# A change to a kernel

A Trainium2 kernel in raw Bass. Each change is traced through the code before it is run; then its result is given, and at the end why.

## The inputs

From the reference program:

~~~python
D_MODEL = 1024
BATCH = 1
SEQ = 256
DEPTH = 2
DEC_BATCH = 8
DEC_SEQ = 4
PAST_LEN = 2048
PAGE_SIZE = 128
N_AB_LAYERS = (DEPTH + 1) // 2
N_C_LAYERS = DEPTH // 2
H_A = 8
N_A = 64
C_A = H_A * N_A
W_LORA = 64
A_LORA = 64
G_LORA = 128
A_SHIFT_COLS = 3 * C_A + W_LORA + A_LORA + G_LORA
RWKV_GN_EPS = 64e-5
H_B = 4
DK_B = 128
DV_B = 128
C_B = H_B * DV_B
RET_CHUNK = 128
ROPE_THETA = 10000.0
RET_GN_EPS = 1e-5
AB_COLS = A_SHIFT_COLS + 2 * H_B * DK_B + 2 * C_B
H_C = 8
DK_C = 128
DV_C = 128
C_C = H_C * DV_C
CONV_W = 4
GDN_CHUNK = 64
N_QKV_C = 2 * H_C * DK_C + C_C
C_COLS = N_QKV_C + 2 * H_C + C_C
D_FF = 2816
LN_EPS = 1e-5
DEEPNORM_ALPHA = (2 * DEPTH) ** 0.25
DEEPNORM_BETA = (8 * DEPTH) ** -0.25
kernel_name = 'rwkv7_retnet_gdn_macaron_deepnorm_step'
~~~

The reference program's inputs, by name, type and shape:

~~~text
x_prompt: float32 [1, 256, 1024]
x_sample: float32 [8, 4, 1024]
state_rwkv_shift: float32 [1, 8, 1792]
state_rwkv: float32 [1, 8, 8, 64, 64]
state_ret: float32 [1, 8, 4, 128, 128]
state_gdn_conv: float32 [1, 8, 3, 3072]
state_gdn: float32 [1, 8, 8, 128, 128]
ln_g: float32 [2, 3, 1024]
ln_b: float32 [2, 3, 1024]
ffn_w_gate: float32 [2, 2, 1024, 2816]
ffn_w_up: float32 [2, 2, 1024, 2816]
ffn_w_down: float32 [2, 2, 2816, 1024]
ab_w_in: float32 [1, 1024, 3840]
ab_w_out: float32 [1, 1024, 1024]
rwkv_mu: float32 [1, 1792]
rwkv_w0: float32 [1, 512]
rwkv_w2: float32 [1, 64, 512]
rwkv_a0: float32 [1, 512]
rwkv_a2: float32 [1, 64, 512]
rwkv_g2: float32 [1, 128, 512]
rwkv_k_k: float32 [1, 512]
rwkv_k_a: float32 [1, 512]
rwkv_r_k: float32 [1, 8, 64]
rwkv_gn_g: float32 [1, 512]
rwkv_gn_b: float32 [1, 512]
ret_gn_g: float32 [1, 512]
ret_gn_b: float32 [1, 512]
gdn_w_in: float32 [1, 1024, 4112]
gdn_conv_w: float32 [1, 4, 3072]
gdn_A_log: float32 [1, 8]
gdn_dt_bias: float32 [1, 8]
gdn_norm_g: float32 [1, 128]
gdn_w_out: float32 [1, 1024, 1024]
~~~

## The kernel

This version passes the check below. Parts that the changes do not touch are left out, as marked.

~~~python
from contextlib import ExitStack
import numpy as np
import concourse.bass as bass
from concourse import mybir
F32 = mybir.dt.float32
F32R = mybir.dt.float32r
ALU = mybir.AluOpType
ACT = mybir.ActivationFunctionType
P = 128
D = 1024
DT = D // P
SEQ, DB, DS = 256, 8, 4
NS = DB * DS
T = SEQ + NS
F = 2816
FT = F // P
ALPHA = 4.0 ** 0.25
# ... lines 18 to 21 left out
LEVELS = 6
# ... lines 23 to 31 left out
RAW, SPL = 4, 2
# ... lines 33 to 42 left out
WARM = 16
ZA_ORDER = [12, 13, 4, 5, 6, 7, 0, 1, 2, 3, 8, 9, 10, 11]
ZPW = 1 + SEQ + DB * 5
def layout_constants():
# ... lines 47 to 67 left out
    first = np.zeros(T, bool)
    first[0:SEQ:CH] = True
    first[SEQ::DS] = True
    allc["scan"] = np.tile(np.where(first, 0.0, 1.0)[None], (P, 1))
# ... lines 72 to 98 left out
    for group in (allc, ab, gd):
        at, parts = 0, []
        for k, v in group.items():
# ... lines 102 to 109 left out
PCOLS = {}
_at = 0
for _n, _w in (("ln_g", 48), ("ln_b", 48), ("mu", ZA), ("w0", 4), ("a0", 4), ("kk", 4), ("ka", 4), ("rk", 4),
               ("gng", 4), ("gnb", 4), ("rgg", 4), ("rgb", 4), ("conv", 4 * QKV), ("ng", 1), ("alog", 1),
               ("dtb", 1)):
# ... lines 115 to 120 stand in the diff
    jobs = []
    def norm(n):
        jobs.extend([("mean", n), ("var", n)])
    def invert(tag):
        for l in range(1, LEVELS):
# ... lines 126 to 189 left out
def bank_of(key):
    return JOBS[key] % JOB_BANKS
def uses_before(key):
    return JOBS[key] // JOB_BANKS
def stage_table():
    table, unit, uses = {}, 0, [0, 0, 0, 0]
    for name, kind, n in STAGES:
        table[name] = (kind, n, unit, list(uses))
        for k in range(n):
            if kind != "down" or k % 2 == 0:
# ... lines 200 to 202 left out
TABLE, UNITS, _ = stage_table()
FIRST_UNIT = {}
for _name, (_kind, _n, _u, _) in TABLE.items():
# ... lines 206 to 209 left out
for _name, _kind, _n in STAGES:
    if _kind == "down":
# ... lines 212 to 214 left out
        W1_ROW[_name] = _a
        _a += _n
N_W1, N_W2 = _a, _b
PHASES = ["ffn0", "norm0", "ab0", "norm1", "ffn1", "norm2", "ffn2", "norm3", "gdn0", "norm4", "ffn3", "norm5"]
PHASE_STAGES = {ph: ([f"up{ph[3]}", f"down{ph[3]}"] if ph[:3] == "ffn" else []) for ph in PHASES}
# ... lines 220 to 225 stand in the diff
M_COLS = 25728
A_Z, A_KT, A_BATCH = 0, 0, 1152
A_A, A_CUM, A_EIN, A_EE = 4736, 5888, 7040, 8192
A_LD, A_KK, A_TB, A_GATE = 9344, 10496, 11648, 12800
A_NAT, A_XK, A_GT, A_H, A_S, A_PC, A_LC, A_SH = 13952, 18560, 21632, 22656, 23680, 24704, 24752, 24880
# ... lines 231 to 236 left out
def delta_kernel(nc, a):
    ctx = ExitStack()
    with ctx:
        def sb(name, cols, dt=F32):
            return ctx.enter_context(nc.sbuf_tensor(name, [P] + list(cols), dt))
        _sems = {}
        def sem(name):
            if name not in _sems:
                _sems[name] = ctx.enter_context(nc.semaphore(name))
            return _sems[name]
        raw = [sb(f"raw{i}", [UW2]) for i in range(RAW)]
        whi = [sb(f"whi{i}", [UW2], F32R) for i in range(SPL)]
# ... lines 249 to 257 stand in the diff
        cst = sb("cst", [CONST_ALL.shape[1]])
        mixc = sb("mixc", [3240])
        par = sb("par", [NPAR])
# ... lines 261 to 268 stand in the diff
        gemm = [ctx.enter_context(nc.psum_tensor(f"gemm{i}", [P, 512], F32)) for i in range(4)]
        jobb = [ctx.enter_context(nc.psum_tensor(f"job{i}", [P, 512], F32)) for i in range(JOB_BANKS)]
        raw_in = [sem(f"raw_in{i}") for i in range(RAW)]
        hi_ready, lo_ready = sem("hi_ready"), sem("lo_ready")
        unit_done = sem("unit_done")
        bank_free = [sem(f"bank_free{i}") for i in range(4)]
        filled = [sem(f"filled{i}") for i in range(JOB_BANKS)]
        drained = [sem(f"drained{i}") for i in range(JOB_BANKS)]
        x_hi, x_lo = sem("x_hi"), [sem("x_lo_even"), sem("x_lo_odd")]
        hid_hi, hid_lo = sem("hid_hi"), sem("hid_lo")
        def C(name, rows=slice(0, P)):
            at, w = CAT[name]
            src = mixc if name in MIX_NAMES else cst
            return src[rows, at:at + w]
        def pc(name, i=0, rows=slice(0, P)):
            at, _ = PCOLS[name]
            return par[rows, at + i:at + i + 1]
        def m(at, *dims, rows=slice(0, P)):
            n = int(np.prod(dims))
            ap = M[rows, at:at + n]
            names = "abcd"[:len(dims)]
            if len(dims) == 1:
                return ap
            return ap.rearrange("p (" + " ".join(names) + ") -> p " + " ".join(names),
                                **dict(zip(names, dims)))
        def full(key):
            return filled[bank_of(key)], uses_before(key) + 1
        def empty(key):
            return drained[bank_of(key)], uses_before(key)
        def out(key):
            return drained[bank_of(key)], uses_before(key) + 1
        def stage_read(eng, stage):
            kind, n, u0, use = TABLE[stage]
            for b in range(4):
                mine = sum(1 for k in range(n) if k % 4 == b and (kind != "down" or k % 2 == 0))
                if mine:
                    eng.wait_ge(bank_free[b], use[b] + mine)
        def wait_count(eng, s, count):
            if not isinstance(count, int) or count > 0:
                eng.wait_ge(s, count)
        def low_parts(eng, ops, version, first, src):
            for d in range(first, DT, 2):
                eng.wait_ge(x_hi, DT * version + d + 1)
                ops.tensor_tensor(xlo[:, d, :], src(d), xhi[:, d, :].bitcast(F32), ALU.subtract
                                  ).then_inc(x_lo[first], 1)
        def bc(ap, dim, n):
            v = ap.unsqueeze(dim)
            shape = list(v.shape)
            shape[dim] = n
            return v.to_broadcast(shape)
        def units(eng, n, body, peel=False, loop=True):
            loops = max((n - 2) // 4, 0) if loop else 0
            first = 1 if peel and loops else 0
            for j in range(4 * first):
                body(0, j)
            if loops > first:
                with eng.Fori(first, loops) as i:
                    for j in range(4):
                        body(i, j)
            for k in range(4 * loops, n):
                body(k // 4, k % 4)
# ... lines 330 to 376 left out
        def ab_tensor(pe, env):
            start, stage = env["start"], env["stage"]
            def fin(ins, key):
                ins.then_inc(filled[bank_of(key)], 1)
# ... lines 381 to 385 left out
            def behind(k):
# ... lines 387 to 608 left out
            def behind_zb(k):
# ... lines 610 to 612 left out
                elif 2 <= k <= 9:
                    t = k - 2
                    pe.wait_ge(bank_free[t % 4], zb_use[t % 4] + t // 4 + 1)
# ... lines 616 to 626 left out
                elif k == 13:
                    pe.wait_ge(bank_free[3], zb_use[3] + 3)
                    for b in range(3):
                        pe.wait_ge(bank_free[b], zb_use[b] + 3)
# ... lines 631 to 691 left out
        def invert_tensor(pe, start, fin, tag, tm, tt, ym, am):
            for l in range(1, LEVELS):
                last = l == LEVELS - 1
# ... lines 695 to 720 left out
        def ab_scalar(act, env):
# ... lines 722 to 724 left out
            def copy(key, dst, src, scale=1.0):
                nc.scalar.activation(dst, src, ACT.Copy, scale=scale).then_inc(drained[bank_of(key)], 1)
            def rows_in(i, j, u0, use):
# ... lines 728 to 731 left out
                act.wait_ge(unit_done, u0 + k + 1)
                nc.scalar.activation(a_zp[:, t, 1:1 + SEQ], gemm[j][:, 0:SEQ], ACT.Copy)
                nc.scalar.activation(a_zp[:, t, 1 + SEQ:ZPW].rearrange("p (b s) -> p b s", s=5)[:, :, 1:5],
                                     gemm[j][:, SEQ:T].rearrange("p (b s) -> p b s", s=DS), ACT.Copy
                                     ).then_inc(bank_free[j], 1)
# ... lines 737 to 740 left out
                elif k in (4, 5, 6):
                    name, dst, bias = (("lora_w", a_ld, "w0"), ("lora_a", a_a, "a0"), ("gate", a_gate, None))[k - 4]
                    for t in range(4):
                        act.wait_ge(*full((name, t)))
                        src = jb((name, t), T)
                        if bias:
                            nc.scalar.activation(dst[:, t, :], src, ACT.Sigmoid, bias=pc(bias, t)
                                                 ).then_inc(drained[bank_of((name, t))], 1)
# ... lines 749 to 753 left out
                elif k == 10:
                    nc.scalar.activation(m(A_TB, 1152), m(A_TB, 1152), ACT.Exp, scale=-0.5).then_inc(sem("knorm"), 1)
# ... lines 756 to 762 left out
            nc.scalar.activation(m(A_CUM, 1152), m(A_CUM, 1152), ACT.Exp, scale=-1.0).then_inc(sem("ecum"), 1)
# ... lines 764 to 807 left out
            def between_zb(i, j, u0, use):
                k = 4 * i + j
                if k >= 12:
                    act.wait_ge(unit_done, u0 + k + 1)
                    nc.scalar.activation(b_z[:, k, :], gemm[j][:, 0:T], ACT.Silu).then_inc(bank_free[j], 1)
                if k == 1:
                    for t in range(4):
                        key = ("gnv", t)
                        act.wait_ge(*full(key))
                        nc.scalar.activation(a_rs[:, t, :], jb(key, T), ACT.Ln, bias=C("eps")[:, 2:3], scale=1.0 / 64
                                             ).then_inc(drained[bank_of(key)], 1)
                elif k == 2:
                    act.wait_ge(*out(("gnv", 3)))
                    nc.scalar.activation(a_rs, a_rs, ACT.Exp, scale=-0.5).then_inc(sem("gn_rstd"), 1)
# ... lines 822 to 845 left out
            def ret_ln(h):
                key = ("rgv", h)
                act.wait_ge(*full(key))
                nc.scalar.activation(b_rt[:, h, :], jb(key, T), ACT.Ln, bias=C("eps")[:, 3:4], scale=1.0 / P
                                     ).then_inc(drained[bank_of(key)], 1)
# ... lines 851 to 854 left out
            nc.scalar.activation(r[:, 0:1152], r[:, 0:1152], ACT.Exp, scale=-0.5).then_inc(sem("rg_rstd"), 1)
            act.wait_ge(sem("y_rwkv"), 1)
            for d in range(DT):
# ... lines 858 to 860 left out
                nc.scalar.activation(xhi[:, d, :], src, ACT.Copy).then_inc(x_hi, 1)
            env["stage"]("abo", env["idle"])
        def invert_scalar(act, tag, ym):
            for l in range(1, LEVELS):
                for j in range(2):
                    for c in range(2):
                        key = ("Y", tag, j, c, l)
                        act.wait_ge(*full(key))
                        nc.scalar.activation(ym[j][half(c)], jobb[bank_of(key)][half(c)].rearrange(
                            "p (h t) -> p h t", h=8), ACT.Copy).then_inc(drained[bank_of(key)], 1)
# ... lines 871 to 1143 left out
        def invert_vector(dve, tag, tm, tt):
            for l in range(1, LEVELS):
                last = l == LEVELS - 1
# ... lines 1147 to 1293 left out
        def gdn_tensor(pe, env):
            start, stage = env["start"], env["stage"]
# ... lines 1296 to 1511 left out
        def gdn_scalar(act, env):
# ... lines 1513 to 1515 left out
            def done(ins, key):
                ins.then_inc(drained[bank_of(key)], 1)
            def copy(key, dst, src, scale=1.0):
                done(nc.scalar.activation(dst, src, ACT.Copy, scale=scale), key)
            def beta(i, j, u0, use):
                act.wait_ge(unit_done, u0 + 1)
                act.wait_ge(sem("const_gd_in"), 16)
                nc.scalar.activation(rows_b, gemm[0][0:HC, 0:T], ACT.Sigmoid)
                nc.scalar.activation(rows_g, gemm[0][R32, 0:T], ACT.Identity, bias=pc("dtb", 0, R32)
                                     ).then_inc(bank_free[0], 1)
            def conv_out(k, slot):
                act.wait_ge(sem("conv"), k * 4 + 4)
                nc.scalar.activation(g_c[:, k, 0:SEQ], g_acc[:, slot, 0:SEQ], ACT.Silu)
                nc.scalar.activation(g_c[:, k, SEQ:T].rearrange("p (b s) -> p b s", s=DS), acc_sample(slot),
                                     ACT.Silu).then_inc(sem("conv_out"), 1)
            def conv_in(k0, behind):
                def consume(i, j, u0, use):
                    k = i * 4 + (k0 + j)
                    act.wait_ge(unit_done, i * 4 + (u0 + j + 1))
                    nc.scalar.activation(g_raw[:, k, 3:3 + SEQ], gemm[j][:, 0:SEQ], ACT.Copy)
                    nc.scalar.activation(g_raw[:, k, 3 + SEQ:PADW].rearrange("p (b s) -> p b s", s=7)[:, :, 3:7],
                                         gemm[j][:, SEQ:T].rearrange("p (b s) -> p b s", s=DS), ACT.Copy
                                         ).then_inc(bank_free[j], 1)
# ... lines 1539 to 1554 left out
            def gate(i, j, u0, use):
                k = 4 * i + j
                act.wait_ge(unit_done, u0 + k + 1)
                nc.scalar.activation(g_zg[:, k, :], gemm[j][:, 0:T], ACT.Copy).then_inc(bank_free[j], 1)
# ... lines 1559 to 1561 left out
                elif k in (2, 3):
                    act.wait_ge(sem("qk_ln"), k - 1)
                    nc.scalar.activation(g_l2[k - 2], g_l2[k - 2], ACT.Exp, scale=-0.5).then_inc(sem("qk_root"), 1)
                elif k == 4:
                    act.wait_ge(sem("g_diff"), 2)
                    for dif in (*g_ym, q_e):
                        nc.scalar.activation(dif, dif, ACT.Exp, scale=-1.0).then_inc(sem("g_dexp"), 1)
# ... lines 1569 to 1582 left out
            def logs(n):
# ... lines 1584 to 1586 left out
                done(nc.scalar.activation(dst, jb(key, w).rearrange("p (h t) -> p h t", h=HC), ACT.Ln,
                                          bias=C("eps")[:, 4:5], scale=1.0 / P), key)
# ... lines 1589 to 1593 left out
            nc.scalar.activation(rows_e, rows_e, ACT.Ln, bias=C("eps", R32)[:, 5:6]).then_inc(sem("soft"), 1)
# ... lines 1595 to 1604 left out
            nc.scalar.activation(g_zg, g_zg, ACT.Silu).then_inc(sem("gated"), 1)
# ... lines 1606 to 1610 left out
            for l in range(1, LEVELS):
# ... lines 1612 to 1620 left out
                elif l == 3:
                    key = ("dsvk", 0)
                    act.wait_ge(*full(key))
                    for n, (dst, col) in enumerate(((q_xv, 0), (q_kd, 2))):
                        for g in range(2):
                            at = (2 * n + g) * P
                            ins = nc.scalar.activation(dst[:, g, :], jb(key)[:, at:at + P], ACT.Copy,
                                                       scale=q_tok[:, col, g:g + 1])
# ... lines 1629 to 1667 left out
            nc.scalar.activation(g_rms, g_rms, ACT.Exp, scale=-0.5).then_inc(sem("rms"), 1)
            act.wait_ge(sem("gdn_s_stored0"), 64)
            for d in range(DT):
                act.wait_ge(sem("y_gdn"), d // 4 + 1)
                nc.scalar.activation(xhi[:, d, :], g_c[:, 16 + d, :], ACT.Copy).then_inc(x_hi, 1)
# ... lines 1673 to 1676 left out
        def gdn_vector(dve, env):
# ... lines 1678 to 1681 left out
            def read(ins, key):
                ins.then_inc(drained[bank_of(key)], 1)
            def none(i, j, u0, use):
                pass
            def conv(k0, behind):
                def consume(i, j, u0, use):
                    k = i * 4 + (k0 + j)
                    dve.wait_ge(bank_free[j], i + (use[j] + 1))
# ... lines 1690 to 1722 left out
            for lo, hi, n in ((0, SEQ, CH), (SEQ, T, DS)):
                a_ = rows_g[:, lo:hi].rearrange("p (c s) -> p c s", s=n)
                o_ = rows_e[:, lo:hi].rearrange("p (c s) -> p c s", s=n)
                V.tensor_tensor(o_, a_[:, :, n - 1:n].to_broadcast([HC, (hi - lo) // n, n]), a_,
                                ALU.subtract).then_inc(sem("rows"), 1)
            dve.wait_ge(sem("rows"), 2)
            for n, src in enumerate((rows_b, rows_g, rows_e)):
                rows = slice(0, HC) if n == 0 else R32
                own = C("sel8", rows).rearrange("p (h c) -> p h c", h=HC)[:, :, 0:NS]
                V.tensor_tensor(q_rows[n], bc(src[:, J2], 1, HC), own, ALU.mult).then_inc(sem("rows4"), 1)
# ... lines 1733 to 1747 left out
            def between(i, j, u0, use):
                k = 4 * i + j
                if k == 1:
# ... lines 1751 to 1757 left out
                    for g in range(2):
                        V.tensor_scalar(q_a[:, g, :].rearrange("p (h t) -> p h t", h=4), g_gb[:, hs(g), J2],
                                        q_tok[:, 1, g:g + 1], None, ALU.subtract).then_inc(sem("g_sub"), 1)
# ... lines 1761 to 1815 left out
            def by_sequence(g):
# ... lines 1817 to 1820 left out
                V.tensor_tensor(q_um, bc(q_u[:, g, :], 1, DB), bc(C("seqs"), 2, P), ALU.mult).then_inc(sem("q_um"), 1)
# ... lines 1822 to 1828 left out
            def gate(n):
# ... lines 1830 to 1832 left out
                dve.wait_ge(sem("gated"), 1)
# ... lines 1834 to 1838 left out
            for l in range(1, LEVELS):
# ... lines 1840 to 1853 left out
                for j in range(2):
# ... lines 1855 to 1859 left out
                    else:
                        V.tensor_tensor(g_tm4[:, 2 * j:2 * j + 2], g_tm4[:, 2 * j:2 * j + 2],
                                        bc(g_tok[:, 0, 2 * j:2 * j + 2, :], 3, CH), ALU.mult).then_inc(sem("g_tb"), 1)
# ... lines 1863 to 1908 left out
        def gdn_pool(pool, env):
# ... lines 1910 to 1929 left out
            for j in range(2):
                pool.wait_ge(sem("g_dexp"), j + 1)
                G.tensor_tensor(g_lt4[:, 2 * j:2 * j + 2], m(G_BATCH + 3072, 4, 4, CH)[:, 2 * j:2 * j + 2],
                                bc(g_tok[:, 0, 2 * j:2 * j + 2, :], 3, CH), ALU.mult).then_inc(sem("g_weighed"), 1)
# ... lines 1934 to 1936 left out
            G.tensor_tensor(q_aq, q_e, bc(C("up4b"), 1, 2), ALU.mult).then_inc(sem("q_up"), 1)
# ... lines 1938 to 1966 left out
            for h in range(4):
                G.tensor_tensor(g_s0[h], g_s0[h], bc(g_egc[:, h, 4:12], 2, P), ALU.mult).then_inc(sem("s0_scaled"), 1)
# ... lines 1969 to 1972 left out
            for ck in range(1, 4):
                for e in range(2):
                    pool.wait_ge(*out(("dKV", ck - 1, e)))
                    pool.wait_ge(*full(("dO", ck - 1, e)))
                    G.tensor_tensor(g_s[ck % 2][:, e], g_s[(ck + 1) % 2][:, e], bc(g_egc[:, e::2, ck], 2, P), ALU.mult
# ... lines 1978 to 1982 left out
            for h in range(4, 8):
                G.tensor_tensor(g_s0[h], g_s0[h], bc(g_egc[:, h, 4:12], 2, P), ALU.mult).then_inc(sem("s0_scaled"), 1)
# ... lines 1985 to 1994 left out
        block = ctx.enter_context(nc.Block())
        phases = PHASES
        @block.sync
        def _(sp):
            for st in [s for ph in phases for s in PHASE_STAGES[ph]]:
                kind, n, u0, _ = TABLE[st]
                src, row, w = (a["w2"], W2_ROW[st], UW2) if kind == "down" else (a["w1"], W1_ROW[st], UW1)
                def load(i, j, u0=u0, src=src, row=row, w=w):
                    sp.wait_ge(lo_ready, i * 4 + (u0 + j - RAW + 1))
                    slot = (u0 + j) % RAW
                    sp.dma_start(raw[slot][:, 0:w], src[i * 4 + (row + j)]).then_inc(raw_in[slot], 16)
                if u0 == 0:
                    for j in range(4):
                        sp.dma_start(raw[j][:, 0:w], src[row + j]).then_inc(raw_in[j], 16)
                    with sp.Fori(1, n // 4) as i:
                        for j in range(4):
                            sp.wait_ge(lo_ready, i * 4 + (j - RAW + 1))
                            sp.dma_start(raw[j][:, 0:w], src[i * 4 + (row + j)]).then_inc(raw_in[j], 16)
                else:
# ... lines 2014 to 2020 stand in the diff
            return UW2 if FIRST_UNIT[unit][1] == "down" else UW1
        def last_unit():
            st = [s for ph in phases for s in PHASE_STAGES[ph]][-1]
            return TABLE[st][2] + TABLE[st][1]
        def next_width(u0, kind, i, j):
            if not isinstance(i, int):
                return UW2 if kind == "down" else UW1
            u = u0 + 4 * i + j + 2
            return width(u) if u < last_unit() else 0
        def left_to_norm(name, i, j):
            return name in NORM_STAGE.values() and isinstance(i, int) and 4 * i + j == TABLE[name][1] - 1
        def second_unit(n):
            u = TABLE[NORM_STAGE[n]][2] + TABLE[NORM_STAGE[n]][1] + 1
            return u if u < last_unit() else None
        def split_hi(act, i, c, w):
            act.wait_ge(raw_in[c % RAW], (i + (c // 4 + 1)) * 16)
            if c >= SPL:
                act.wait_ge(unit_done, i * 4 + (c - SPL + 1))
            nc.scalar.activation(whi[c % SPL][:, 0:w], raw[c % RAW][:, 0:w], ACT.Copy).then_inc(hi_ready, 1)
        def split_lo(dve, i, c, w):
            dve.wait_ge(hi_ready, i * 4 + (c + 1))
            nc.vector.tensor_tensor(wlo[c % SPL][:, 0:w], raw[c % RAW][:, 0:w],
                                    whi[c % SPL][:, 0:w].bitcast(F32), ALU.subtract).then_inc(lo_ready, 1)
        @block.tensor
        def _(pe):
            at = [0]
            def start(key):
                assert JOBS[key] == at[0], (key, at[0])
# ... lines 2049 to 2056 stand in the diff
                    if kind == "down":
                        bank, parts, f0 = gemm[j - j % 2], 11, 11 * (j % 2)
# ... lines 2059 to 2066 stand in the diff
                        wait_count(pe, bank_free[j], i + use[j])
                    for q in range(parts):
                        w = slice(q * P, (q + 1) * P)
                        first = q == 0 and f0 == 0
# ... lines 2071 to 2092 stand in the diff
                bank = start(("mean", n))
                pe.wait_ge(sem("summed"), n + 1)
                pe.matmul(bank[:, 0:T], C("mean"), xsum[:], start=True, stop=False)
# ... lines 2096 to 2101 stand in the diff
                    mm = pe.matmul(bank[:, 0:T], C("mean"), x[:, d, :], start=(d == 0), stop=(d == DT - 1))
                mm.then_inc(filled[bank_of(("var", n))], 1)
                keep_warm(n)
            env = dict(start=start, stage=stage)
# ... lines 2106 to 2112 stand in the diff
                elif kind == "ab":
                    ab_tensor(pe, env)
                elif kind == "gdn":
                    gdn_tensor(pe, env)
        @block.scalar
        def _(act):
            chain = [0]
            def link(ins):
                chain[0] += 1
                ins.then_inc(sem("act_chain"), 1)
                act.wait_ge(sem("act_chain"), chain[0])
            def stage(name, consume):
                kind, n, u0, use = TABLE[name]
                def body(i, j):
                    w = next_width(u0, kind, i, j)
                    if kind not in SPLIT_FIRST:
                        consume(i, j, u0, use)
                    if w and not left_to_norm(name, i, j):
                        split_hi(act, i, u0 + j + 2, w)
                    if kind in SPLIT_FIRST:
                        consume(i, j, u0, use)
                units(act, n, body, peel=u0 == 0 or kind in SPLIT_FIRST, loop=kind not in WRITTEN_OUT)
            def silu(i, j, u0, use):
                if j % 2 == 0:
# ... lines 2137 to 2143 stand in the diff
                nc.scalar.activation(act_scratch[:, 0:1], act_scratch[:, 1:2], func)
            def norm(n):
# ... lines 2146 to 2163 stand in the diff
                    if f"norm{n}" != phases[-1]:
                        nc.scalar.activation(xhi[:, d, :], r3[:, d, :], ACT.Identity, bias=b).then_inc(x_hi, 1)
                    else:
                        nc.scalar.activation(x[:, d, :], r3[:, d, :], ACT.Identity, bias=b).then_inc(sem("x_new"), 1)
                if f"norm{n}" != phases[-1]:
                    for d in range(DT):
                        nc.scalar.activation(x[:, d, :], r3[:, d, :], ACT.Identity, bias=pc("ln_b", n * DT + d)
                                             ).then_inc(sem("x_new"), 1)
            for q in range(2):
                act.dma_start(x[:, 4 * q:4 * q + 4, :], a["x"][:, 4 * q:4 * q + 4, :]).then_inc(sem(f"x_in{q}"), 16)
            for q in range(2):
                split_hi(act, 0, q, UW1)
                act.wait_ge(sem(f"x_in{q}"), 16)
                for d in range(4 * q, 4 * q + 4):
                    nc.scalar.activation(xhi[:, d, :], x[:, d, :], ACT.Copy).then_inc(x_hi, 1)
            act.wait_ge(sem("scratch_set"), 1)
            env = dict(link=link, stage=stage, idle=idle)
            for ph in phases:
# ... lines 2182 to 2188 stand in the diff
                elif kind == "ab":
                    ab_scalar(act, env)
                elif kind == "gdn":
                    gdn_scalar(act, env)
        @block.vector
        def _(dve):
            chain = [0]
            def link(ins):
                chain[0] += 1
                ins.then_inc(sem("dve_chain"), 1)
                dve.wait_ge(sem("dve_chain"), chain[0])
            def stage(name, consume):
                kind, n, u0, use = TABLE[name]
                def body(i, j):
                    w = next_width(u0, kind, i, j)
                    if kind not in SPLIT_FIRST:
                        consume(i, j, u0, use)
                    if w and not left_to_norm(name, i, j):
                        split_lo(dve, i, u0 + j + 2, w)
                    if kind in SPLIT_FIRST:
                        consume(i, j, u0, use)
                units(dve, n, body, peel=u0 == 0 or kind in SPLIT_FIRST, loop=kind not in WRITTEN_OUT)
            def gated(ffn):
                def consume(i, j, u0, use):
                    if j % 2 == 1:
                        h = j // 2
# ... lines 2215 to 2229 stand in the diff
                    nc.vector.scalar_tensor_tensor(out=r3[:, d, :], in0=x[:, d, :], scalar=scale,
# ... lines 2231 to 2240 stand in the diff
                                                  ALU.subtract)
                    if d < DT - 1:
# ... lines 2243 to 2255 stand in the diff
                        dve.wait_ge(x_hi, DT * X_VERSION[n] + d + 1)
                        nc.vector.scalar_tensor_tensor(out=xlo[:, d, :], in0=r3[:, d, :],
                                                       scalar=pc("ln_b", n * DT + d),
                                                       in1=xhi[:, d, :].bitcast(F32), op0=ALU.add,
                                                       op1=ALU.subtract).then_inc(x_lo[d % 2], 1)
            for q in range(2):
                split_lo(dve, 0, q, UW1)
                dve.wait_ge(sem(f"x_in{q}"), 16)
                for d in (4 * q, 4 * q + 2):
                    dve.wait_ge(x_hi, d + 1)
                    nc.vector.tensor_tensor(xlo[:, d, :], x[:, d, :], xhi[:, d, :].bitcast(F32), ALU.subtract
                                            ).then_inc(x_lo[0], 1)
            env = dict(link=link, stage=stage, residual=residual)
# ... lines 2269 to 2276 stand in the diff
                    ab_vector(dve, env)
                elif kind == "gdn":
                    gdn_vector(dve, env)
# ... lines 2280 to 2285 stand in the diff
                ins.then_inc(sem("pool_chain"), 1)
                pool.wait_ge(sem("pool_chain"), chain[0])
            def sum_tiles(n):
                kind, _, _, use = TABLE[NORM_STAGE[n]]
                for d in range(DT - 1):
                    bank = 2 * (d % 2) if kind == "down" else d % 4
                    pool.wait_ge(bank_free[bank], use[bank] + (d // 2 if kind == "down" else d // 4) + 1)
                    if d == 0:
                        continue
                    ins = nc.gpsimd.tensor_tensor(xsum[:], r3[:, 0, :] if d == 1 else xsum[:], r3[:, d, :], ALU.add)
                    if d < DT - 2:
                        link(ins)
                ins.then_inc(sem("summed"), 1)
            def split_hidden(ffn):
# ... lines 2300 to 2306 stand in the diff
                                            ALU.subtract).then_inc(hid_lo, 1)
# ... lines 2308 to 2313 stand in the diff
            pool.dma_start(mixc[:, 0:CONST_AB.shape[1]], a["const_ab"]).then_inc(sem("const_in"), 16)
            pool.dma_start(par[:], a["par"]).then_inc(sem("const_in"), 16)
            pool.dma_start(g2w2, a["lora"]).then_inc(sem("const_in"), 16)
            for ph in phases:
# ... lines 2318 to 2323 stand in the diff
                        pool.wait_ge(sem("stored"), 80)
                    if n == 1 and "gdn0" in phases:
                        pool.dma_start(mixc[:, 0:CONST_GD.shape[1]], a["const_gd"]).then_inc(sem("const_gd_in"), 16)
                elif kind == "ab":
                    ab_pool(pool, env)
# ... lines 2329 to 2341 left out
def lay_out(i):
# ... lines 2343 to 2346 left out
    for name, kind, n in STAGES:
        if kind == "up":
# ... lines 2349 to 2351 left out
        elif kind == "down":
# ... lines 2353 to 2375 left out
    par = np.zeros((P, NPAR), f)
# ... lines 2377 to 2379 left out
    put("ln_g", _tiles(i["ln_g"].reshape(-1)))
    put("ln_b", _tiles(i["ln_b"].reshape(-1)))
# ... lines 2382 to 2426 left out
~~~

## The check

Each version is built for the chip and then run in the instruction-level simulator with its race detector on. The run must end, and the outputs must be finite and agree with the reference within bounds. A version can fail by a data race, a semaphore race, a deadlock, NaN or inf, wrong values, a read of memory that it has not written, or a refusal by the build. The simulator fills memory that was never written with NaN and refuses most reads of bytes that still belong to an earlier tile.

## Change 1, to the kernel above

~~~diff
--- before.py
+++ after.py
@@ -115,6 +115,7 @@
     PCOLS[_n] = (_at, _w)
     _at += _w
 NPAR = _at
+LN_B = PCOLS["ln_b"][0]
 JOB_BANKS = 4
 NAT_ORDER = (0, 3, 1, 2)
 def plan_jobs():
@@ -220,6 +221,8 @@
 PHASE_STAGES["ab0"] = ["za", "zb", "abo"]
 PHASE_STAGES["gdn0"] = ["ba", "qk", "v", "zg", "gdo"]
 NORM_STAGE = {0: "down0", 1: "abo", 2: "down1", 3: "down2", 4: "gdo", 5: "down3"}
+LATE_SCALE = {1: 1, 2: 2, 4: 3}
+TX = T + 2
 X_VERSION = {0: 1, 1: 3, 2: 4, 3: 5, 4: 7}
 FFN_VERSION = {0: 0, 1: 3, 2: 4, 3: 7}
 MIX_NAMES = {"blk", "id64", "rot", "cos", "sin", "rdec", "rdec4", "zeta", "zeta4", "xi", "xi4", "sel8"}
@@ -249,9 +252,11 @@
         wlo = [sb(f"wlo{i}", [UW2], F32R) for i in range(SPL)]
         x = sb("x", [DT, T])
         with ExitStack() as region:
-            xhi = region.enter_context(nc.sbuf_tensor("xhi", [P, DT, T], F32R))
-            xlo = region.enter_context(nc.sbuf_tensor("xlo", [P, DT, T], F32R))
-        s0_space = sb("s0_space", [2 * DT * T])
+            xhi_all = region.enter_context(nc.sbuf_tensor("xhi", [P, DT, TX], F32R))
+            xlo_all = region.enter_context(nc.sbuf_tensor("xlo", [P, DT, TX], F32R))
+        xhi, xlo = xhi_all[:, :, 0:T], xlo_all[:, :, 0:T]
+        s0_space = sb("s0_space", [2 * DT * TX])
+        rstd = sb("rstd", [TX])
         xsum = sb("xsum", [T])
         act_scratch = sb("act_scratch", [2])
         r = sb("r", [DT * T])
@@ -261,8 +266,9 @@
         with ExitStack() as region:
             hhi = region.enter_context(nc.sbuf_tensor("hhi", [P, FT, T], F32R))
             hlo = region.enter_context(nc.sbuf_tensor("hlo", [P, FT, T], F32R))
-            sg = region.enter_context(nc.sbuf_tensor("sg", [P, 2, T], F32))
+            sg = region.enter_context(nc.sbuf_tensor("sg", [P, 2, TX], F32))
             hb = region.enter_context(nc.sbuf_tensor("hb", [P, 2, T], F32))
+            ub = region.enter_context(nc.sbuf_tensor("ub", [P, 2, TX], F32))
         M = ctx.enter_context(nc.sbuf_tensor("M", [P, M_COLS], F32))
         r3 = r[:].rearrange("p (d t) -> p d t", d=DT)
         kr = r[:].rearrange("p (t x s) -> p t x s", t=4, x=2)
@@ -2014,7 +2020,7 @@
                     units(sp, n, load)
             n = int(phases[-1][-1])
             for q in range(2):
-                sp.wait_ge(sem("x_new"), DT * n + 4 * q + 4)
+                sp.wait_ge(sem("x_new"), DT * (n - len(LATE_SCALE)) + 4 * q + 4)
                 sp.dma_start(a["y"][:, 4 * q:4 * q + 4, :], x[:, 4 * q:4 * q + 4, :]).then_inc(sem("y_stored"), 16)
             sp.wait_ge(sem("y_stored"), 32)
         def width(unit):
@@ -2049,8 +2055,12 @@
                 at[0] += 1
                 wait_count(pe, *empty(key))
                 return jobb[bank_of(key)]
-            def stage(name, version, behind=None):
+            def stage(name, version, behind=None, late=None):
                 kind, n, u0, use = TABLE[name]
+                w_ = T if late is None else TX
+                if late is not None:
+                    var_bank = start(("var", late))
+                    k_ = sorted(LATE_SCALE).index(late) + 1
                 def body(i, j):
                     pe.wait_ge(lo_ready, i * 4 + (u0 + j + 1))
                     s = (u0 + j) % SPL
@@ -2059,8 +2069,11 @@
                         hi, lo = hhi, hlo
                     else:
                         bank, parts, f0 = gemm[j], 8, 0
-                        hi, lo = xhi, xlo
+                        hi, lo = xhi_all, xlo_all
                     first_unit = isinstance(i, int) and i == 0 and j == 0
+                    if first_unit and late is not None:
+                        pe.wait_ge(sem("bias_hi"), k_)
+                        pe.wait_ge(sem("bias_lo"), k_)
                     if kind == "down" and isinstance(i, int) and i == 0 and j < 2:
                         pe.wait_ge(hid_lo, FT * version + 11 * (j + 1))
                     if kind != "down" or j % 2 == 0:
@@ -2071,22 +2084,27 @@
                         last = q == parts - 1 and (kind != "down" or j % 2 == 1)
                         if first_unit and kind != "down":
                             pe.wait_ge(x_hi, DT * version + q + 1)
-                        pe.matmul(bank[:, 0:T], whi[s][:, w], hi[:, f0 + q, :], start=first, stop=False)
-                        pe.matmul(bank[:, 0:T], wlo[s][:, w], hi[:, f0 + q, :], start=False, stop=False)
+                        pe.matmul(bank[:, 0:w_], whi[s][:, w], hi[:, f0 + q, 0:w_], start=first, stop=False)
+                        pe.matmul(bank[:, 0:w_], wlo[s][:, w], hi[:, f0 + q, 0:w_], start=False, stop=False)
                         if first_unit and kind != "down":
                             pe.wait_ge(x_lo[q % 2], DT // 2 * version + q // 2 + 1)
-                        mm = pe.matmul(bank[:, 0:T], whi[s][:, w], lo[:, f0 + q, :], start=False, stop=last)
+                        mm = pe.matmul(bank[:, 0:w_], whi[s][:, w], lo[:, f0 + q, 0:w_], start=False, stop=last)
+                        if first_unit and late is not None:
+                            pe.wait_ge(sem("squared"), DT * late + q + 1)
+                            sq = pe.matmul(var_bank[:, 0:T], C("mean"), x[:, q, :], start=q == 0, stop=q == DT - 1)
+                            if q == DT - 1:
+                                sq.then_inc(filled[bank_of(("var", late))], 1)
                     mm.then_inc(unit_done, 1)
                     if behind:
                         behind(4 * i + j)
                 units(pe, n, body, peel=True, loop=kind not in WRITTEN_OUT)
-            def keep_warm(n):
+            def keep_warm(n, count=WARM):
                 if f"norm{n}" == phases[-1]:
                     return
                 names = [name for name, _, _ in STAGES]
                 bank_use = TABLE[names[names.index(NORM_STAGE[n]) + 1]][3][0]
                 wait_count(pe, bank_free[0], bank_use)
-                for _ in range(WARM):
+                for _ in range(count):
                     pe.matmul(gemm[0][:, 0:T], C("mean"), xsum[:], start=True, stop=True)
             def norm(n):
                 pe.wait_ge(sem("const_in"), 64)
@@ -2096,6 +2114,9 @@
                 stage_read(pe, NORM_STAGE[n])
                 pe.matmul(bank[:, 0:T], C("mean"), r3[:, DT - 1, :], start=False, stop=True
                           ).then_inc(filled[bank_of(("mean", n))], 1)
+                if n in LATE_SCALE:
+                    keep_warm(n, 4)
+                    return
                 bank = start(("var", n))
                 for d in range(DT):
                     pe.wait_ge(sem("squared"), DT * n + d + 1)
@@ -2106,7 +2127,7 @@
             for ph in phases:
                 kind, n = ph[:-1], int(ph[-1])
                 if kind == "ffn":
-                    stage(f"up{n}", FFN_VERSION[n])
+                    stage(f"up{n}", FFN_VERSION[n], late={v: k for k, v in LATE_SCALE.items()}.get(n))
                     stage(f"down{n}", n)
                 elif kind == "norm":
                     norm(n)
@@ -2137,7 +2158,16 @@
                     act.wait_ge(unit_done, i * 4 + (u0 + j + 1))
                     if j == 0 or j == 2:
                         wait_count(act, bank_free[j + 1], i + use[j + 1])
-                    nc.scalar.activation(sg[:, j // 2, :], gemm[j][:, 0:T], ACT.Silu).then_inc(bank_free[j], 1)
+                    nc.scalar.activation(sg[:, j // 2, 0:T], gemm[j][:, 0:T], ACT.Silu).then_inc(bank_free[j], 1)
+            def late_stage(name, k):
+                kind, n, u0, use = TABLE[name]
+                def body(i, j):
+                    split_hi(act, i, u0 + j + 2, next_width(u0, kind, i, j))
+                    if j % 2 == 0:
+                        act.wait_ge(bank_free[j], i + (use[j] + 1))
+                        o = sg[:, j // 2, 0:T]
+                        nc.scalar.activation(o, o, ACT.Silu, bias=sg[:, j // 2, T:T + 1]).then_inc(sem("gate_on"), 1)
+                units(act, n, body, peel=True)
             def idle(i, j, u0, use):
                 pass
             def preload(func):
@@ -2146,18 +2176,28 @@
                 if n == 0:
                     act.wait_ge(sem("const_in"), 64)
                 preload(ACT.Sqrt)
+                late = n in LATE_SCALE
+                if late:
+                    split_hi(act, 0, second_unit(n), width(second_unit(n)))
+                    nc.scalar.activation(xhi_all[:, :, T:TX], bc(par[:, LN_B + DT * n:LN_B + DT * n + DT], 2, 2), ACT.Copy
+                                         ).then_inc(sem("bias_hi"), 1)
                 for d in range(DT):
                     if d < DT - 1:
                         act.wait_ge(sem("centred"), (DT - 1) * n + d + 1)
                     else:
                         act.wait_ge(*out(("mean", n)))
+                    if late:
+                        nc.scalar.activation(xhi[:, d, :], r3[:, d, :], ACT.Copy, scale=pc("ln_g", n * DT + d)
+                                             ).then_inc(x_hi, 1)
                     nc.scalar.activation(x[:, d, :], r3[:, d, :], ACT.Square).then_inc(sem("squared"), 1)
-                if second_unit(n):
+                if second_unit(n) and not late:
                     split_hi(act, 0, second_unit(n), width(second_unit(n)))
                 act.wait_ge(*full(("var", n)))
                 eps = C("eps")[:, (0 if n in (1, 4) else 1):][:, 0:1]
-                nc.scalar.activation(m(0, T), jobb[bank_of(("var", n))][:, 0:T], ACT.Sqrt,
+                nc.scalar.activation(rstd[:, 0:T], jobb[bank_of(("var", n))][:, 0:T], ACT.Sqrt,
                                      bias=eps).then_inc(drained[bank_of(("var", n))], 1)
+                if late:
+                    return
                 for d in range(DT):
                     act.wait_ge(sem("scaled"), DT * n + d + 1)
                     b = pc("ln_b", n * DT + d)
@@ -2182,7 +2222,10 @@
                 kind, n = ph[:-1], int(ph[-1])
                 if kind == "ffn":
                     preload(ACT.Silu)
-                    stage(f"up{n}", silu)
+                    if n == 0:
+                        stage("up0", silu)
+                    else:
+                        late_stage(f"up{n}", n - 1)
                     stage(f"down{n}", idle)
                 elif kind == "norm":
                     norm(n)
@@ -2215,15 +2258,36 @@
                         dve.wait_ge(unit_done, i * 4 + (u0 + j + 1))
                         dve.wait_ge(bank_free[j - 1], i + (use[j - 1] + 1))
                         wait_count(dve, hid_lo, i * 2 + FT * ffn)
-                        nc.vector.tensor_tensor(hb[:, h, :], sg[:, h, :], gemm[j][:, 0:T],
+                        nc.vector.tensor_tensor(hb[:, h, :], sg[:, h, 0:T], gemm[j][:, 0:T],
                                                 ALU.mult).then_inc(bank_free[j], 1)
                 return consume
-            def residual(scale, kind):
+            def late_stage(name, k):
+                kind, n, u0, use = TABLE[name]
+                V = nc.vector
+                def body(i, j):
+                    h = j // 2
+                    dve.wait_ge(unit_done, i * 4 + (u0 + j + 1))
+                    if j % 2 == 0:
+                        wait_count(dve, sem("hidden"), i * 2 + (FT * k + h - 1))
+                        V.tensor_tensor(sg[:, h, :], gemm[j][:, 0:TX], rstd[:], ALU.mult).then_inc(bank_free[j], 1)
+                    else:
+                        V.tensor_tensor(ub[:, h, :], gemm[j][:, 0:TX], rstd[:], ALU.mult).then_inc(bank_free[j], 1)
+                    split_lo(dve, i, u0 + j + 2, next_width(u0, kind, i, j))
+                    if j % 2 == 1:
+                        dve.wait_ge(bank_free[j], i + (use[j] + 1))
+                        dve.wait_ge(sem("gate_on"), i * 2 + (FT * k + h + 1))
+                        wait_count(dve, hid_lo, i * 2 + (FT * (k + 1) + h - 1))
+                        V.scalar_tensor_tensor(out=hb[:, h, :], in0=ub[:, h, 0:T], scalar=ub[:, h, T:T + 1],
+                                               in1=sg[:, h, 0:T], op0=ALU.add, op1=ALU.mult).then_inc(sem("hidden"), 1)
+                units(dve, n, body, peel=True)
+            def residual(scale, kind, late=None):
                 def consume(i, j, u0, use):
                     if kind == "down":
                         if j % 2 == 0:
                             return
                         bank, d = j - 1, i * 2 + j // 2
+                        if late is not None:
+                            dve.wait_ge(sem("x_late"), d + (DT * late + 1))
                     else:
                         bank, d = j, i * 4 + j
                     dve.wait_ge(unit_done, i * 4 + (u0 + j + 1))
@@ -2231,10 +2295,23 @@
                                                    in1=gemm[bank][:, 0:T], op0=ALU.mult,
                                                    op1=ALU.add).then_inc(bank_free[bank], 1)
                 return consume
+            def unscaled_low(n, d):
+                dve.wait_ge(x_hi, DT * X_VERSION[n] + d + 1)
+                nc.vector.scalar_tensor_tensor(out=xlo[:, d, :], in0=r3[:, d, :], scalar=pc("ln_g", n * DT + d),
+                                               in1=xhi[:, d, :].bitcast(F32), op0=ALU.mult, op1=ALU.subtract
+                                               ).then_inc(x_lo[d % 2], 1)
             def norm(n, stage_name):
                 if n == 0:
+                    dve.wait_ge(sem("scale_set"), 1)
                     dve.wait_ge(sem("const_in"), 64)
                 stage_read(dve, stage_name)
+                late = n in LATE_SCALE
+                if late:
+                    split_lo(dve, 0, second_unit(n), width(second_unit(n)))
+                    k_ = sorted(LATE_SCALE).index(n) + 1
+                    dve.wait_ge(sem("bias_hi"), k_)
+                    nc.vector.tensor_tensor(xlo_all[:, :, T:TX], bc(par[:, LN_B + DT * n:LN_B + DT * n + DT], 2, 2),
+                                            xhi_all[:, :, T:TX].bitcast(F32), ALU.subtract).then_inc(sem("bias_lo"), 1)
                 dve.wait_ge(*full(("mean", n)))
                 for d in range(DT):
                     ins = nc.vector.tensor_tensor(r3[:, d, :], r3[:, d, :], jobb[bank_of(("mean", n))][:, 0:T],
@@ -2243,13 +2320,20 @@
                         ins.then_inc(sem("centred"), 1)
                     else:
                         ins.then_inc(drained[bank_of(("mean", n))], 1)
+                    if late and d > 0:
+                        unscaled_low(n, d - 1)
+                if late:
+                    unscaled_low(n, DT - 1)
+                    dve.wait_ge(*out(("var", n)))
+                    link(nc.vector.reciprocal(rstd[:, 0:T], rstd[:, 0:T]))
+                    return
                 if second_unit(n):
                     split_lo(dve, 0, second_unit(n), width(second_unit(n)))
                 dve.wait_ge(*out(("var", n)))
-                link(nc.vector.reciprocal(m(T, T), m(0, T)))
+                link(nc.vector.reciprocal(rstd[:, 0:T], rstd[:, 0:T]))
                 for d in range(DT):
                     nc.vector.scalar_tensor_tensor(out=r3[:, d, :], in0=r3[:, d, :], scalar=pc("ln_g", n * DT + d),
-                                                   in1=m(T, T), op0=ALU.mult, op1=ALU.mult
+                                                   in1=rstd[:, 0:T], op0=ALU.mult, op1=ALU.mult
                                                    ).then_inc(sem("scaled"), 1)
                 if f"norm{n}" != phases[-1]:
                     for d in range(DT):
@@ -2269,8 +2353,11 @@
             for ph in phases:
                 kind, n = ph[:-1], int(ph[-1])
                 if kind == "ffn":
-                    stage(f"up{n}", gated(n))
-                    stage(f"down{n}", residual(2.0 * ALPHA, "down"))
+                    if n == 0:
+                        stage("up0", gated(n))
+                    else:
+                        late_stage(f"up{n}", n - 1)
+                    stage(f"down{n}", residual(2.0 * ALPHA, "down", n - 1 if n else None))
                 elif kind == "norm":
                     norm(n, NORM_STAGE[n])
                 elif kind == "ab":
@@ -2280,6 +2367,7 @@
         @block.gpsimd
         def _(pool):
             nc.gpsimd.memset(act_scratch[:], 1.0).then_inc(sem("scratch_set"), 1)
+            nc.gpsimd.memset(rstd[:], 1.0).then_inc(sem("scale_set"), 1)
             chain = [0]
             def link(ins):
                 chain[0] += 1
@@ -2300,7 +2388,10 @@
                 use = TABLE[f"up{ffn}"][3]
                 def tile(i, h):
                     f = i * 2 + h
-                    pool.wait_ge(bank_free[2 * h + 1], i + (use[2 * h + 1] + 1))
+                    if ffn == 0:
+                        pool.wait_ge(bank_free[2 * h + 1], i + (use[2 * h + 1] + 1))
+                    else:
+                        pool.wait_ge(sem("hidden"), f + (FT * (ffn - 1) + 1))
                     nc.gpsimd.tensor_copy(hhi[:, f, :], hb[:, h, :]).then_inc(hid_hi, 1)
                     pool.wait_ge(hid_hi, f + (FT * ffn + 1))
                     nc.gpsimd.tensor_tensor(hlo[:, f, :], hb[:, h, :], hhi[:, f, :].bitcast(F32),
@@ -2308,6 +2399,12 @@
                 with pool.Fori(0, FT // 2) as i:
                     tile(i, 0)
                     tile(i, 1)
+            def late_x(ffn):
+                n = {v: k for k, v in LATE_SCALE.items()}[ffn]
+                for d in range(DT):
+                    link(nc.gpsimd.tensor_tensor(x[:, d, :], r3[:, d, :], rstd[:, 0:T], ALU.mult))
+                    nc.gpsimd.tensor_scalar(x[:, d, :], x[:, d, :], pc("ln_g", n * DT + d), pc("ln_b", n * DT + d),
+                                            ALU.mult, ALU.add).then_inc(sem("x_late"), 1)
             env = dict(link=link)
             low_parts(pool, nc.gpsimd, 0, 1, lambda d: x[:, d, :])
             pool.dma_start(cst[:], a["const"]).then_inc(sem("const_in"), 16)
@@ -2318,6 +2415,8 @@
                 kind, n = ph[:-1], int(ph[-1])
                 if kind == "ffn":
                     split_hidden(n)
+                    if n > 0:
+                        late_x(n)
                 elif kind == "norm":
                     sum_tiles(n)
                     if n == 1:
~~~

### Trace

1. The diff in order.
 - `LN_B`, `LATE_SCALE = {1: 1, 2: 2, 4: 3}` and `TX = 290` are new.
 - `xhi_all`/`xlo_all` are `[DT, TX]` with T-wide views; `s0_space` grows to match; `rstd` is new; `sg` widens and `ub` is added in the region aliased by `M`.
 - The SP output wait on `x_new` becomes `DT * (n - 3) + 4q + 4`.
 - PE `stage` gains `late`: 290 columns, waits on `bias_hi`/`bias_lo`, and variance matmuls inside the first unit. PE `norm` returns early for late norms.
 - ACT gains `late_stage` (`gate_on`). Its late `norm` writes the bias columns and unscaled `xhi`, then returns after the Sqrt.
 - DVE gains `late_stage` (`hidden`), `unscaled_low`, an `x_late` wait in `residual`, and an early return in late norms.
 - Pool gains the memset of `rstd` (`scale_set`), the `hidden` wait and `late_x`.

2. Space. `xhi_all` and `xlo_all` grow by 64 bytes each and `rstd` adds 1160, so 1288 bytes per partition. `ub` ends at about 2·25344 + 2320 + 2304 + 2320 = 57632 bytes, inside the 102912 bytes of `M`. The width of `cst` is left out, so the total cannot be formed.

3. Job order. Does `start(("var", late))` keep `JOBS[key] == at[0]`? `norm(n)` lists mean then var, PE runs mean n, then the up stage opens with var n. The late dict inverts to {1: 1, 2: 2, 3: 4}, so ffn0 gets `None`. The variance bank is a `jobb` bank, separate from `gemm[0]`, so the two interleaved groups do not clear each other's written bits. Closed.

4. First unit of up1. PE at q waits `x_hi` 24+q+1, then `x_lo`, then `squared` 8+q+1. ACT at d waits `centred` 7+d+1, writes `xhi`, then the square. DVE at d centres tile d, then runs `unscaled_low(d-1)`, which waits `x_hi` 24+d. ACT has written tile d-1 after `centred` for d-1, so no cycle appears. At d = 7 the centring increments `drained` of mean, ACT waits `out(("mean", n))`, and DVE then waits `x_hi` 32. Closed.

5. Bias columns. Can the early write of `xhi_all[:, :, T:TX]` meet the PE reading abo? ACT first runs `split_hi` for `second_unit(1)`, c = u0+n+1, whose wait is `unit_done >= u0+n`, the last abo unit. DVE writes its half after `bias_hi`. PE waits both with k_ = 1, 2, 3. For norm4 the storage shared with the gdn state was released by `act.wait_ge(sem("gdn_s_stored0"), 64)` before gdo. `par` is covered by `const_in` 64. Closed.

6. Scale vector. `memset(rstd[:], 1.0)` supplies columns T:TX; DVE waits `scale_set` in norm0, before its centring lets ACT reach the Sqrt. Sqrt and reciprocal touch only 0:T, and `link` waits for the reciprocal. The result is (W·gc)·rstd + W·b, with W·b in column T unscaled. The algebra holds.

7. `late_stage`, k = 0.
 - At i=0, h=0 the `hidden` count is -1 and is skipped; h=1 gives 0; i=1, h=0 gives 1, which releases f=0; the last, i=10, h=1, gives 20, which releases f=19.
 - `gate_on` at f is f+1. Before the blocking wait at j=1, DVE has already split unit u+2 and ACT has issued the gate after its own split of the j=0 trip, so no cycle.
 - `hid_lo` at i=0, h=0 is 22·1-1 = 21, which ffn0 satisfies.
 - `bank_free[j]` even is now incremented by DVE rather than ACT, once per trip still. Closed.

8. `late_x`. Pool reaches it after all `hidden` waits, so the squares in `x` were consumed (var filled, Sqrt, reciprocal, up stage). The residual waits `x_late >= d + 8*late + 1` before it overwrites `r3[:, d, :]`. For ffn1, d=0, that is 1; for ffn3 it is 17. Three late calls give 24 in all. Closed.

9. `ub` covers about columns 13828 to 14408 of `M`, so it reaches past `A_NAT` at 13952. Does a store of the ab phase still read there? Pool's `pool.wait_ge(sem("stored"), 80)` is printed, but the users of `A_NAT` and their waits are left out. This stays open.

10. Cumulative counts of norms that now return early. Four semaphores count per norm.
 - `centred`: 7 per norm, incremented in every norm, since the centring loop stands before the early return. Agrees with `(DT - 1) * n`.
 - `squared`: 8 in every norm. Agrees.
 - `x_new`: 8 only in norms 0, 3 and 5. SP was changed to `DT * (5 - 3) + 4q + 4` = 20 and 24, which agrees.
 - `scaled`: the increment is in `nc.vector.scalar_tensor_tensor(... in1=rstd[:, 0:T] ...).then_inc(sem("scaled"), 1)`, behind the DVE early `return`. Only norms 0, 3 and 5 reach it.

11. The reader of `scaled` on ACT is unchanged: `act.wait_ge(sem("scaled"), DT * n + d + 1)`.
 - norm0: wants 1 to 8, DVE supplies 1 to 8. Passes.
 - norm1 and norm2: ACT returns before the wait; DVE adds nothing. The count stays 8.
 - norm3, d=0: wants 8·3+0+1 = 25. DVE in norm3 raises 8 to 16 and no further.
 - DVE then waits in norm3 for `x_hi` at `DT * X_VERSION[3] + d + 1` = 41. Only ACT could provide it, behind its wait for 25.
 - PE going into gdn0 needs the same new `x_hi`. All stand still.
 Could another increment fill the gap? No printed late-path line increments `scaled`: late DVE code increments `centred`, `x_lo`, `bias_lo`, `hidden`, `bank_free`, `lo_ready`, `drained` and the chain. The nearest substitute would need 16 more increments before norm3. norm5 would fail the same way, wanting 41 to 48 against at most 24.

12. Weighing. The shortfall on `scaled` is certain on every schedule at norm3: 16 reached, 25 wanted. The open point in step 9 would come earlier, in ffn1, but rests on unprinted lines. The arithmetic of the late scaling and its new handshakes holds, and `x_new` was rebased for the skipped norms while `scaled` was not. The forecast is that ACT blocks in norm3, DVE behind it on `x_hi`, and the run never ends.

Verdict before the run: it deadlocks (chance of passing: 3 in 100).

### Result

The version deadlocked.

~~~text
DeadlockException: Deadlock detected!
simulate(): machine quiescent with 61 timeline(s) still parked — deadlock:
  core 0 I-11530: parked on SemWait { wait: SyncWait { sync_type: semaphore, id: 119, ant_name: Some("x_hi"), wait_mode: sem_ge_imm, wait_value: Some(41), wait_reg: None }, receive_overhead_ns: 7 }
  core 0 I-13065: parked on SemWait { wait: SyncWait { sync_type: semaphore, id: 220, ant_name: Some("conv_rows"), wait_mode: sem_ge_imm, wait_value: Some(1), wait_reg: None }, receive_overhead_ns: 8 }
  core 0 I-13367: parked on SemWait { wait: SyncWait { sync_type: semaphore, id: 105, ant_name: Some("lo_ready"), wait_mode: sem_ge_reg, wait_value: None, wait_reg: Some("SP_tmp_536") }, receive_overhead_ns: 0 }
[cut]
~~~

## Trying a fix

Steps 10 and 11 found it: `x_hi` 41 in the message is the norm3 wait behind ACT's `scaled` 25 against a reachable 16. The cut list omits `scaled`. Its reader must subtract the late norms already passed, giving bases 0, 8 and 16.

~~~diff
--- before.py
+++ after.py
@@ -2200,5 +2200,5 @@
                     return
                 for d in range(DT):
-                    act.wait_ge(sem("scaled"), DT * n + d + 1)
+                    act.wait_ge(sem("scaled"), DT * (n - sum(1 for v in LATE_SCALE if v < n)) + d + 1)
                     b = pc("ln_b", n * DT + d)
                     if f"norm{n}" != phases[-1]:
~~~

The wait becomes 1 to 8 in norm0, 9 to 16 in norm3 and 17 to 24 in norm5, exactly what DVE supplies, so each tile still follows its own scaling. No memory is added. The remaining risk is what the deadlock hid: an unprinted `x_new` reader in gdn with the old base, or a gdn store from `M` under the new `ub` in ffn3. The counts printed for ffn3 agree. Chance of passing: 77 in 100.

The patched version passed the check.

The run confirms the new base: norm3 and norm5 complete, and the unprinted `x_new` readers and gdn stores that the forecast guessed at raise no failure in the simulator; the patched version was not run on a chip. The patch cures the fault, adds no order and gives up nothing. One correction: "is the norm3 wait" is not settled, because the message names no engine, and PE's likely wait at the start of gdn0 asks for the same count.

## Why change 1 failed

The deciding rule comes from the code: a cumulative wait must count the increments that execute.

The old kernel was protected because all six norms ran the increment, so `DT * n` was the true base.

A chip would hang too (not run): the missing increments are absent from the program, and the Trainium skill's page on debugging hangs lists an unsatisfiable semaphore wait as a cause.

The trace in hindsight. Step 11 decided it, and step 10 set it up by contrasting `scaled` with the rebased `x_new`, whose 20 and 24 recount correctly. Step 10's count of four semaphores per norm leaves out `summed`, which Pool raises once in every norm and PE awaits at `n + 1`; it agrees, so the forecast does not change.

Step 9 rested on left-out users of `A_NAT`, and part of step 5 (norm4, gdn state storage) on left-out gdn lines. The patched version keeps the same `ub` and bias columns and passes, so for the simulator both doubts are settled. The chip is not run. Step 2's unfinished space total is also settled, since the failing version reached simulation.

To carry over. When a change makes some iterations return early, list every semaphore incremented behind that return and recompute the base of each cumulative wait on it, in the iterations that remain as well as at the final consumer.
